# A change to a kernel

A Trainium2 kernel in Tile. Each change is traced through the code before it is run; then its result is given, and at the end why.

## The inputs

From the reference program:

~~~python
D_MODEL = 1024
BATCH = 1
SEQ = 512
DEPTH = 2
N_EVEN = (DEPTH + 1) // 2
N_ODD = DEPTH // 2
POOL_WINDOWS = (2, 4, 8, 16)
N_POOL_GROUPS = len(POOL_WINDOWS)
POOL_DIM = D_MODEL // 2
POOL_GROUP = POOL_DIM // N_POOL_GROUPS
HEAD_DIM = 64
N_HEADS = (D_MODEL // 2) // HEAD_DIM
N_KV_HEADS = 2
GQ = N_HEADS // N_KV_HEADS
Q_DIM = N_HEADS * HEAD_DIM
KV_DIM = N_KV_HEADS * HEAD_DIM
WINDOW = 128
BLOCK = 128
ROPE_THETA = 10000.0
MIX_IN_DIM = POOL_DIM + Q_DIM + 2 * KV_DIM
MIX_OUT_DIM = POOL_DIM + Q_DIM
MAX_POS_OFFSET = 1024
SSM_EXPAND = 2
SSM_D_INNER = SSM_EXPAND * D_MODEL
SSM_HEAD_DIM = 64
SSM_HEADS = SSM_D_INNER // SSM_HEAD_DIM
SSM_GROUPS = 8
SSM_STATE = 128
SSM_CONV = 4
SSM_CHUNK = 128
SSM_CONV_DIM = SSM_D_INNER + 2 * SSM_GROUPS * SSM_STATE
SSM_IN_DIM = SSM_D_INNER + SSM_CONV_DIM + SSM_HEADS
D_FF = 2816
FFN_CONV = 3
NORM_EPS = 1e-6
SSM_NORM_EPS = 1e-5
kernel_name = "hybrid_pool_swa_ssd_convffn"
~~~

The reference program's inputs, by name, type and shape:

~~~text
x: float32 [1, 512, 1024]
positions: int32 [1, 512]
norm_mix: float32 [2, 1024]
norm_ffn: float32 [2, 1024]
norm_final: float32 [1024]
mix_w_in: float32 [1, 1024, 1280]
pool_w: float32 [1, 4, 128, 128]
pool_scale: float32 [1, 512]
attn_sinks: float32 [1, 8]
mix_w_out: float32 [1, 1024, 1024]
ssm_w_in: float32 [1, 1024, 6176]
ssm_conv_w: float32 [1, 4, 4096]
ssm_conv_b: float32 [1, 4096]
ssm_dt_bias: float32 [1, 32]
ssm_A_log: float32 [1, 32]
ssm_D: float32 [1, 32]
ssm_norm: float32 [1, 2048]
ssm_w_out: float32 [1, 2048, 1024]
ffn_w_up: float32 [2, 1024, 5632]
ffn_conv_w: float32 [2, 3, 5632]
ffn_conv_b: float32 [2, 5632]
ffn_w_down: float32 [2, 2816, 1024]
~~~

## The kernel

This version passes the check below. Parts that the changes do not touch are left out, as marked.

~~~python
import math
from contextlib import ExitStack
import numpy as np
import concourse.bacc as bacc
import concourse.bass as bass
import concourse.tile as tile
from concourse import mybir
from concourse._compat import with_exitstack
from concourse.bass_utils import run_bass_kernel_spmd
F32 = mybir.dt.float32
F32R = mybir.dt.float32r
I32 = mybir.dt.int32
# ... lines 13 to 17 left out
P = 128
T = 512
NB = T // P
D = 1024
KD = D // P
# ... lines 23 to 26 left out
GROUPS = 8
POOL_WINDOWS = (2, 4, 8, 16)
EPS = 1e-6
SSM_EPS = 1e-5
C_NMIX = 0
C_NFFN = 16
C_NFIN = 32
C_PSC = 40
C_FW = 44
C_FB = C_FW + 2 * 3 * 44
C_SW = C_FB + 2 * 44
C_SB = C_SW + 4 * 32
C_SNW = C_SB + 32
C_SD = C_SNW + 16
NPAR = C_SD + 16
K_ID = 0
K_TRI = 128
K_ONE = 256
K_MASK = 384
K_INVF = 640
K_CNT = 641
# ... lines 48 to 54 stand in the diff
PI_C2 = 0.0019350051879882812
PI_C3 = 3.0199159795074593e-07
PI_LIM = 3.1415925
@with_exitstack
def trunk_kernel(ctx: ExitStack, tc: tile.TileContext, io):
    nc = tc.nc
    V, A, G, PE = nc.vector, nc.scalar, nc.gpsimd, nc.tensor
    cp = ctx.enter_context(tc.tile_pool(name="cp", bufs=1))
    wp = ctx.enter_context(tc.tile_pool(name="wp", bufs=2))
    sp = ctx.enter_context(tc.tile_pool(name="sp", bufs=2))
    tp = ctx.enter_context(tc.tile_pool(name="tp", bufs=2))
    pp = ctx.enter_context(tc.tile_pool(name="pp", bufs=2, space=PSUM))
    dp = ctx.enter_context(tc.tile_pool(name="dp", bufs=1, space=DRAM))
    uid = [0]
    def nm(s):
        uid[0] += 1
        return f"{s}{uid[0]}"
    def at(tag="A", dt=F32R):
        return sp.tile([P, T], dt, tag="A", name=nm("a"), bufs=16)
    def ct(dt=F32):
        return sp.tile([P, T], dt, tag="C", name=nm("c"), bufs=16)
    def bt(dt=F32R):
        return sp.tile([P, 4, T], dt, tag="B", name=nm("b"), bufs=4)
    def t2(tag, bufs, dt=F32):
        return tp.tile([P, T], dt, tag=tag, name=nm(tag), bufs=bufs)
    def mm():
        return pp.tile([P, T], F32, tag="mm", name=nm("mm"), bufs=4)
    def aux():
        return pp.tile([P, T], F32, tag="aux", name=nm("ax"), bufs=2)
    def yps2():
        return pp.tile([P, 2, T], F32, tag="yp", name=nm("yp"), bufs=1)
    x = cp.tile([P, KD, T], F32, name="x")
    par = cp.tile([P, NPAR], F32, name="par")
    con = cp.tile([P, NCON], F32, name="con")
    row = cp.tile([P, 72], F32, name="row")
    nc.sync.dma_start(par[:, :C_NFFN], io["par"][:, :C_NFFN])
    nc.sync.dma_start(x[:, 0, :], io["xT"][:, 0, :])
    idle = t2("sq", 2)
    V.memset(idle[:], 1.0)
    first = tp.tile([P, 1], F32, tag="first", name="first", bufs=1)
    V.memset(first[:], 1.0)
    A.activation(first[:], first[:], AF.Copy)
    ips = aux()
    for _ in range(WARMUP):
        PE.matmul(ips[:], lhsT=idle[:, P : 2 * P], rhs=idle[:], start=True, stop=True)
    ident = con[:, K_ID : K_ID + P]
    tri = con[:, K_TRI : K_TRI + P]
    swap = con[:, K_ROT : K_ROT + P]
    ones = con[:, K_ONE : K_ONE + P]
    def pc(c):
        return par[:, c : c + 1]
    def load_split(src, kt=8, cols=P):
        w = wp.tile([P, 8, P], F32, tag="w", name=nm("w"), bufs=3)
        h = wp.tile([P, 8, P], F32R, tag="wh", name=nm("wh"), bufs=3)
        l = wp.tile([P, 8, P], F32R, tag="wl", name=nm("wl"), bufs=3)
        nc.sync.dma_start(w[:, :kt, :cols], src)
        A.activation(h[:, :kt, :cols], w[:, :kt, :cols], AF.Copy)
        V.tensor_tensor(out=l[:, :kt, :cols], in0=w[:, :kt, :cols],
                        in1=h[:, :kt, :cols].bitcast(F32), op=ALU.subtract)
        return h, l
    def gemm(ps, ws, kt, rh, rl, first=True, last=True, ts=slice(0, T)):
        h, l = ws
        for k in range(kt):
# ... lines 118 to 123 stand in the diff
                               op0=ALU.mult, op1=ALU.subtract)
    class Stat:
        def __init__(self, count, width=T, lanes=(G,), late=0):
            self.n, self.w, self.lanes, self.late = 0, width, lanes, count - late
            self.parts = []
        def add(self, src):
            w = self.w
            lane = self.n % len(self.lanes)
            self.n += 1
            if len(self.parts) <= lane or self.n > self.late:
                sq = t2("X" if self.n > self.late + 1 else "sacc", 2)
                A.activation(sq[:, :w], src, AF.Square)
                self.parts.append(sq)
            else:
# ... lines 138 to 145 stand in the diff
                    PE.matmul(ps[:, c : c + 1], lhsT=part[:, c * P : (c + 1) * P], rhs=ones[:, 0:1],
                              start=i == 0, stop=i == len(self.parts) - 1)
            sm = tp.tile([P, 4, NB], F32, tag="rt", name=nm("rt"), bufs=2)
            v, s, r, q = (sm[:, i, :nb] for i in range(4))
            V.tensor_scalar(v, ps[:, 0:nb], 1.0 / dim, eps, op0=ALU.mult, op1=ALU.add)
            A.activation(s, v, AF.Sqrt)
            V.reciprocal(r, s)
# ... lines 153 to 167 stand in the diff
        def split(self, k):
            h, l = at(), at()
            split_scaled(x[:, k, :], pc(self.wcol0 + k), h[:], l[:])
            self.hs.append(h[:])
            self.ls.append(l[:])
        def square(self, k):
            self.stat.add(x[:, k, :])
        def tile(self, k):
            self.split(k)
            self.square(k)
    def add_residual(n, ps, rb=None):
        if rb is not None:
            t = t2("p", 3)
            V.tensor_tensor(out=t[:], in0=ps[:], in1=rb[:], op=ALU.mult)
            V.tensor_tensor(out=x[:, n, :], in0=x[:, n, :], in1=t[:], op=ALU.add)
        else:
            V.tensor_tensor(out=x[:, n, :], in0=ps[:], in1=x[:, n, :], op=ALU.add)
    def scaled(ps, rb, out):
        V.tensor_tensor(out=out, in0=ps, in1=rb[:], op=ALU.mult)
    def conv(src, dst, taps, b):
        A.activation(dst, src, AF.Identity, scale=pc(taps[-1]), bias=pc(b))
        for s in range(1, len(taps)):
            V.scalar_tensor_tensor(out=dst[:, s:], in0=src[:, : T - s], scalar=pc(taps[-1 - s]),
                                   in1=dst[:, s:], op0=ALU.mult, op1=ALU.add)
    def finish_out(down, nj, kh, kl):
        H = T // 2
        warm = tp.tile([P, 1], F32, tag="warm", name="warm", bufs=1)
        A.activation(warm[:], ones[:, 0:1], AF.Sqrt)
        ws = []
        for n in range(KD):
            w = wp.tile([P, 8, P], F32, tag="w", name=nm("w"), bufs=3)
            nc.sync.dma_start(w[:, :nj, :], down[n])
            hl = []
            for q in range(2):
                h, l = ((ct(F32R) if n >= KD // 2 else at()).rearrange("p (k m) -> p k m", k=4) for _ in range(2))
                wq = w[:, 4 * q : 4 * q + 4, :]
                A.activation(h, wq, AF.Copy)
                V.tensor_tensor(out=l, in0=wq, in1=h.bitcast(F32), op=ALU.subtract)
                hl.append((h, l))
            ws.append(hl)
        def run(ts):
            w = ts.stop - ts.start
            stat = Stat(KD, w, late=1)
            for n in range(KD):
                ps = mm()
                for q in range(2):
                    gemm(ps[:, :w], ws[n][q], 4, kh[4 * q :], kl[4 * q :], first=q == 0, last=q == 1, ts=ts)
                V.tensor_tensor(out=x[:, n, ts], in0=ps[:, :w], in1=x[:, n, ts], op=ALU.add)
                stat.add(x[:, n, ts])
            return stat
        body, rest = slice(0, H), slice(H, T)
        rb, _ = run(body).finish(D, EPS)
        stat = run(rest)
        for k in range(KD):
            V.scalar_tensor_tensor(out=x[:, k, body], in0=x[:, k, body], scalar=pc(C_NFIN + k),
                                   in1=rb[:, :H], op0=ALU.mult, op1=ALU.mult)
            nc.sync.dma_start(io["out"][k * P : (k + 1) * P, body], x[:, k, body])
        os = [tp.tile([P, 4, H], F32, tag="X", name=nm("o"), bufs=2) for _ in range(2)]
        for k in range(KD):
            A.activation(os[k // 4][:, k % 4, :], x[:, k, rest], AF.Copy, scale=pc(C_NFIN + k))
        pb, _ = stat.finish(D, EPS, copy=False)
        out = io["out"].rearrange("(k p) t -> p k t", p=P)
        for k in range(0, KD, 2):
            o = os[k // 4][:, k % 4 : k % 4 + 2, :]
            V.tensor_tensor(out=o, in0=o, in1=pb[:, :H].unsqueeze(1).to_broadcast([P, 2, H]), op=ALU.mult)
            nc.sync.dma_start(out[:, k : k + 2, rest], o)
    def ffn(layer, cur, nxt):
        rb, _ = cur.stat.finish(D, EPS)
        up, down = io["wup"], io["wdn"]
        for part, (j0, nj) in enumerate(FF_PARTS):
            kh, kl = [], []
            if part % 2 == 0 and layer == 0 or part % 2 == 1 and layer == 1:
                for j in range(nj):
                    kh.append(ct(F32R)[:])
                    kl.append(ct(F32R)[:])
            else:
                for q in range((nj + 3) // 4):
                    h4, l4 = bt(), bt()
                    for i in range(min(4, nj - 4 * q)):
                        kh.append(h4[:, i, :])
                        kl.append(l4[:, i, :])
            for jj in range(nj):
                j = j0 + jj
                cc = []
                for half in range(2):
                    f = half * NF + j
                    ws = load_split(up[layer, f])
                    ps = mm()
                    gemm(ps[:], ws, KD, cur.hs, cur.ls)
                    p = t2("p", 3)
                    scaled(ps[:], rb, p[:])
                    c = t2("acc", 3)
                    w0 = C_FW + layer * 132 + f
                    conv(p[:], c[:], (w0, w0 + 44, w0 + 88), C_FB + layer * 44 + f)
                    cc.append(c)
                u, g = cc
                A.activation(g[:], g[:], AF.Silu)
                V.tensor_tensor(out=u[:], in0=u[:], in1=g[:], op=ALU.mult)
                A.activation(kh[jj], u[:], AF.Copy)
                V.tensor_tensor(out=kl[jj], in0=u[:], in1=kh[jj].bitcast(F32), op=ALU.subtract)
            if part == len(FF_PARTS) - 1 and nxt is None:
                finish_out(down[layer, :, :, j0 : j0 + nj, :], nj, kh, kl)
                return
            for n in range(KD):
                ws = load_split(down[layer, n, :, j0 : j0 + nj, :], nj)
                ps = mm()
                gemm(ps[:], ws, nj, kh, kl)
# ... lines 275 to 281 stand in the diff
        phase, shift, sign = (con[:, K_PH + i : K_PH + i + 1] for i in range(3))
        V.tensor_copy(ang[:], pos[:])
        V.tensor_scalar(ang[:], ang[:], con[:, K_INVF : K_INVF + 1], 0.0, op0=ALU.mult, op1=ALU.add)
        V.tensor_scalar(n[:], ang[:], INV2PI, phase, op0=ALU.mult, op1=ALU.add)
        V.tensor_scalar(n[:], n[:], MAGIC, MAGIC, op0=ALU.add, op1=ALU.subtract)
        V.scalar_tensor_tensor(out=r[:], in0=n[:], scalar=-PI_C1, in1=ang[:], op0=ALU.mult, op1=ALU.add)
        V.scalar_tensor_tensor(out=r[:], in0=n[:], scalar=-PI_C2, in1=r[:], op0=ALU.mult, op1=ALU.add)
        V.scalar_tensor_tensor(out=r[:], in0=n[:], scalar=-PI_C3, in1=r[:], op0=ALU.mult, op1=ALU.add)
# ... lines 290 to 295 stand in the diff
            t = t2("L", 3)
            for head in range(2):
                nc.sync.dma_start(t[64 * head : 64 * head + 64, :], r[64 * half : 64 * half + 64, :])
            res.append(t)
        return res
# ... lines 301 to 331 stand in the diff
                G.tensor_copy(dst[:, :sh], src[:, :sh])
                G.tensor_tensor(out=dst[:, sh:], in0=src[:, sh:], in1=src[:, : T - sh], op=ALU.add)
# ... lines 334 to 381 stand in the diff
            V.tensor_tensor(out=es, in0=row[:, 64:72], in1=m, op=ALU.subtract)
            A.activation(es, es, AF.Exp)
            for i in range(8):
                si = sms[i][:, k0:]
                A.activation(si, si, AF.Exp, bias=neg[:, i : i + 1], accum_out=l[:, i : i + 1])
            V.tensor_tensor(out=l, in0=l, in1=es, op=ALU.add)
            V.reciprocal(r, l)
# ... lines 389 to 435 stand in the diff
        nc.sync.dma_start(wd[:], io["wdt"])
        wn = par[:, C_NMIX + 8 : C_NMIX + 16].unsqueeze(2).to_broadcast([P, KD, NH])
        V.tensor_tensor(out=wd[:], in0=wd[:], in1=wn, op=ALU.mult)
        dfm = mm()
        for k in range(KD):
            q = slice(k % 4 * NH, k % 4 * NH + NH)
            PE.matmul(dfm[q, :], lhsT=wd[:, k, :], rhs=x[:, k, :], start=k < 4, stop=k >= 4)
        dfs = t2("p", 3)
        A.activation(dfs[:], dfm[:], AF.Copy)
        dps = aux()
        for c in range(NB):
            PE.transpose(dps[:, c * P : (c + 1) * P], dfs[:, c * P : (c + 1) * P], ident)
        sd = cp.tile([P, 7, P], F32, name="sd")
        dt, av, acs, dec, dbc, e1, e2 = (sd[:, i, :] for i in range(7))
        def v3(a):
            return a.rearrange("p (c h) -> p c h", h=NH)
        V.reduce_sum(v3(dt), dps.rearrange("p (c q h) -> p c h q", c=NB, q=4), axis=AX.X)
        V.tensor_tensor(out=v3(dt), in0=v3(dt), in1=rt.unsqueeze(2).to_broadcast([P, NB, NH]), op=ALU.mult)
        V.tensor_tensor(out=v3(dt), in0=v3(dt), in1=row[:, 0:NH].unsqueeze(1).to_broadcast([P, NB, NH]),
                        op=ALU.add)
        A.activation(e1, dt, AF.Abs)
        A.activation(e1, e1, AF.Exp, scale=-1.0)
        V.tensor_scalar(e2, e1, 2.0, 0.0, op0=ALU.add, op1=ALU.add)
        V.reciprocal(e2, e2)
        V.tensor_tensor(out=e1, in0=e1, in1=e2, op=ALU.mult)
        V.tensor_tensor(out=e2, in0=e1, in1=e1, op=ALU.mult)
        V.tensor_scalar(av, e2, 1.0 / 17.0, 0.0, op0=ALU.mult, op1=ALU.add)
        for d in (15.0, 13.0, 11.0, 9.0, 7.0, 5.0, 3.0):
            V.scalar_tensor_tensor(out=av, in0=av, scalar=1.0 / d, in1=e2, op0=ALU.add, op1=ALU.mult)
        V.scalar_tensor_tensor(out=av, in0=av, scalar=1.0, in1=e1, op0=ALU.add, op1=ALU.mult)
        V.tensor_scalar(e1, dt, 0.0, 0.0, op0=ALU.max, op1=ALU.add)
        V.scalar_tensor_tensor(out=dt, in0=av, scalar=2.0, in1=e1, op0=ALU.mult, op1=ALU.add)
        ea = tp.tile([P, NH], F32, tag="ea", name="ea", bufs=1)
        A.activation(ea[:], row[:, NH : 2 * NH], AF.Exp)
        V.scalar_tensor_tensor(out=v3(av), in0=v3(dt), scalar=-1.0,
                               in1=ea[:].unsqueeze(1).to_broadcast([P, NB, NH]), op0=ALU.mult, op1=ALU.mult)
        ps = aux()
        PE.matmul(ps[:, 0:P], lhsT=tri, rhs=av, start=True, stop=True)
        PE.matmul(ps[:, P : 2 * P], lhsT=ones, rhs=av, start=True, stop=True)
        PE.matmul(ps[:, 2 * P : 3 * P], lhsT=av, rhs=tri, start=True, stop=True)
        V.tensor_copy(acs, ps[:, 0:P])
        V.tensor_tensor(out=dec, in0=ps[:, P : 2 * P], in1=acs, op=ALU.subtract)
        A.activation(dec, dec, AF.Exp)
        A.activation(dbc, ps[:, P : 2 * P], AF.Exp)
# ... lines 480 to 482 left out
        stat = Stat(16)
        y4 = [bt(F32) for _ in range(4)]
        yv = [y4[i // 4][:, i % 4, :] for i in range(16)]
        def project(t):
            ws = load_split(io["wsi"][t])
            ps = mm()
            gemm(ps[:], ws, KD, cur.hs, cur.ls)
            return ps
        def project_conv(t, dst):
            ps = project(t)
            p = t2("p", 3)
            scaled(ps[:], rb, p[:])
            c = t - 16
            conv(p[:], dst, tuple(C_SW + 32 * i + c for i in range(4)), C_SB + c)
            A.activation(dst, dst, AF.Silu)
        for g in range(GROUPS):
            zs, xs = [], []
            for i in range(2):
                ps = project(2 * g + i)
                z = ct()
                scaled(ps[:], rb, z[:])
                A.activation(z[:], z[:], AF.Silu)
# ... lines 505 to 512 left out
            pb = aux()
# ... lines 514 to 517 left out
            X = tp.tile([P, NB, 4, 64], F32, tag="X", name=nm("X"), bufs=2)
            XD = tp.tile([P, 3, 4, 64], F32, tag="XD", name=nm("XD"), bufs=1)
            dt4, dec4 = (v3(a)[:, :, 4 * g : 4 * g + 4].unsqueeze(3) for a in (dt, dec))
            for t in range(2):
# ... lines 522 to 524 left out
                hs = slice(2 * t, 2 * t + 2)
                V.tensor_tensor(out=X[:, :, hs, :], in0=px.rearrange("p (c h d) -> p c h d", c=NB, h=2),
                                in1=dt4[:, :, hs, :].to_broadcast([P, NB, 2, 64]), op=ALU.mult)
            G.tensor_tensor(out=XD[:], in0=X[:, 0:3], in1=dec4[:, 0:3].to_broadcast([P, 3, 4, 64]),
                            op=ALU.mult)
            pcb = aux()
            for c in range(NB):
                cs = slice(c * P, (c + 1) * P)
                PE.matmul(pcb[:, cs], lhsT=Bt[:, cs], rhs=Ct[:, cs], start=True, stop=True)
            cb = ct()
            V.tensor_tensor(out=cb.rearrange("p (c l) -> p c l", c=NB),
                            in0=pcb.rearrange("p (c l) -> p c l", c=NB),
                            in1=tri.unsqueeze(1).to_broadcast([P, NB, P]), op=ALU.mult)
            Y2 = yps2()
            Y = [Y2[:, t, :] for t in range(2)]
            prev = None
            for c in range(NB):
                cs = slice(c * P, (c + 1) * P)
                h0 = c * NH + 4 * g
                R = tp.tile([P, 4, P], F32, tag="R", name=nm("R"), bufs=3)
                nc.sync.dma_start(R[:], scr[h0 : h0 + 4, :].partition_broadcast(P))
                L = tp.tile([P, 4, P], F32, tag="L", name=nm("L"), bufs=3)
                for r in range(4):
                    V.tensor_scalar(L[:, r, :], R[:, r, :], acs[:, h0 + r : h0 + r + 1], 0.0,
                                    op0=ALU.subtract, op1=ALU.min)
                A.activation(L[:], L[:], AF.Exp)
                V.tensor_tensor(out=L[:], in0=L[:], in1=cb[:, cs].unsqueeze(1).to_broadcast([P, 4, P]),
                                op=ALU.mult)
                if c:
                    A.activation(R[:], R[:], AF.Exp)
                    G.tensor_tensor(out=R[:], in0=R[:], in1=Ct[:, cs].unsqueeze(1).to_broadcast([P, 4, P]),
                                    op=ALU.mult)
                yr = [Y2[(r % 2) * 64 : (r % 2) * 64 + 64, r // 2, cs] for r in range(4)]
                for r in range(4):
                    PE.matmul(yr[r], lhsT=X[:, c, r, :], rhs=L[:, r, :], start=True, stop=c == 0)
                if c:
                    for r in range(4):
                        PE.matmul(yr[r], lhsT=prev[:, r, :], rhs=R[:, r, :], start=False, stop=True)
                if c < NB - 1:
                    pst = aux()[:, :256].rearrange("p (r d) -> p r d", r=4)
                    PE.matmul(pst, lhsT=Bk[:, cs], rhs=XD[:, c], start=True, stop=True)
                    new = tp.tile([P, 4, 64], F32, tag="S", name=nm("S"), bufs=3)
                    if c == 0:
                        V.tensor_copy(new[:], pst)
                    else:
                        for r in range(4):
                            V.scalar_tensor_tensor(out=new[:, r, :], in0=prev[:, r, :],
                                                   scalar=dbc[:, h0 + r : h0 + r + 1], in1=pst[:, r, :],
                                                   op0=ALU.mult, op1=ALU.add)
                    prev = new
            for t in range(2):
                f = 2 * g + t
                V.scalar_tensor_tensor(out=yv[f], in0=xs[t][:], scalar=pc(C_SD + f), in1=Y[t],
                                       op0=ALU.mult, op1=ALU.add)
                V.tensor_tensor(out=yv[f], in0=yv[f], in1=zs[t][:], op=ALU.mult)
                stat.add(yv[f])
        kh, kl = [], []
        for f in range(16):
            h, l = (at(), at()) if f < 8 else (ct(F32R), ct(F32R))
            split_scaled(yv[f], pc(C_SNW + f), h[:], l[:])
            kh.append(h[:])
            kl.append(l[:])
        rb2 = None
        for n in range(KD):
            ps = mm()
            for half in range(2):
                ws = load_split(io["wso"][n, :, 8 * half : 8 * half + 8, :])
                gemm(ps[:], ws, 8, kh[8 * half :], kl[8 * half :], first=half == 0, last=half == 1)
            if rb2 is None:
                rb2, _ = stat.finish(2 * D, SSM_EPS)
# ... lines 595 to 631 stand in the diff
def _constants():
    c = np.zeros((P, NCON), np.float32)
    i = np.arange(P)
    c[:, K_ID : K_ID + P] = np.eye(P)
    c[:, K_TRI : K_TRI + P] = i[:, None] <= i[None, :]
    c[:, K_ROT : K_ROT + P] = np.eye(P)[i ^ 32]
    c[:, K_PH] = np.where(i < 64, 0.25, 0.0)
    c[:, K_PH + 1] = np.where(i < 64, 0.5 * math.pi, 0.0)
    c[:, K_PH + 2] = np.where((i >= 64) & (i % 64 < 32), -1.0, 1.0)
    c[:, K_ONE : K_ONE + P] = 1.0
    rel = i[:, None] + P - np.arange(2 * P)[None, :]
    c[:, K_MASK : K_MASK + 256] = np.where((rel >= 0) & (rel < P), 0.0, -1e30)
    inv = (10000.0 ** (-np.arange(0, 64, 2) / 64.0)).astype(np.float32)
    c[:, K_INVF] = inv[i % 32]
    t = np.arange(16)
    for g, w in enumerate(POOL_WINDOWS):
        c[:, K_CNT + 16 * g : K_CNT + 16 * (g + 1)] = w / np.minimum(t + 1, w)
    return c
def _tiled(w):
    k, n = w.shape
    return np.ascontiguousarray(w.reshape(k // P, P, n // P, P).transpose(2, 1, 0, 3))
def _cols(v):
    return v.reshape(-1, P).T
def _layout(i):
    i = {k: np.asarray(v) for k, v in i.items()}
    a = {}
    a["xT"] = np.ascontiguousarray(i["x"][0].T.reshape(KD, P, T).transpose(1, 0, 2))
    a["pos"] = np.ascontiguousarray(i["positions"].reshape(1, T))
# ... lines 660 to 662 left out
    a["wmi"] = _tiled(i["mix_w_in"][0][:, cols])
    wmo = _tiled(i["mix_w_out"][0][np.concatenate([np.arange(512), 512 + qcols])])
    a["wmo"] = np.ascontiguousarray(wmo.reshape(4, 2, P, 2, 4, P).transpose(3, 0, 2, 1, 4, 5).reshape(2, 4, P, 8, P))
    a["poolw"] = np.ascontiguousarray(i["pool_w"][0].transpose(1, 0, 2))
    wsi = i["ssm_w_in"][0]
    a["wsi"] = _tiled(wsi[:, : 6144])
    a["wdt"] = np.ascontiguousarray(wsi[:, 6144:].reshape(KD, P, NH).transpose(1, 0, 2))
# ... lines 670 to 672 left out
    par = [_cols(i["norm_mix"]), _cols(i["norm_ffn"]), _cols(i["norm_final"]), _cols(i["pool_scale"]),
           _cols(i["ffn_conv_w"]), _cols(i["ffn_conv_b"]), _cols(i["ssm_conv_w"]), _cols(i["ssm_conv_b"]),
           _cols(i["ssm_norm"]), _cols(np.repeat(i["ssm_D"].reshape(-1), 64))]
    a["par"] = np.ascontiguousarray(np.concatenate(par, axis=1))
    a["row"] = np.concatenate([i["ssm_dt_bias"].reshape(-1), i["ssm_A_log"].reshape(-1),
                               i["attn_sinks"].reshape(-1)]).reshape(1, 72)
    a["con"] = _constants()
    return a
def kernel(**inputs):
    arrays = _layout(inputs)
    nc = bacc.Bacc("TRN2", target_bir_lowering=False, num_devices=1)
    io = {k: nc.dram_tensor(k, v.shape, mybir.dt.from_np(v.dtype), kind="ExternalInput").ap()
          for k, v in arrays.items()}
    io["out"] = nc.dram_tensor("out", (D, T), F32, kind="ExternalOutput").ap()
    with tile.TileContext(nc, schedule_with_timeline_sim=True) as tc:
        trunk_kernel(tc, io)
    r = run_bass_kernel_spmd(nc, [arrays], core_ids=[0])
    return np.ascontiguousarray(r.results[0]["out"].T)[None]
~~~

## The check

Each version is built for the chip and then run in the instruction-level simulator with its race detector on. The run must end, and the outputs must be finite and agree with the reference within bounds. A version can fail by a data race, a semaphore race, a deadlock, NaN or inf, wrong values, a read of memory that it has not written, or a refusal by the build. The simulator fills memory that was never written with NaN and refuses most reads of bytes that still belong to an earlier tile. Tile gives a tile its slot at its first write; tiles of one tag take their slots in the order in which the code first writes them, while other ready work may be reordered; a deadlock over slots is found when the kernel is built. The race detector takes semaphore waits and drains, with what follows from them, as order. Queue order serves between TensorE's matmuls and transposes, except in the row-tile case below; on another engine it does not order a compute instruction's write after an earlier compute instruction's read, whatever the distance. It also counts as data races, when nothing orders them, two engines on one PSUM bank and 32-partition quadrant, reads included; two matmuls from different row tiles of one tiling mode into one bank and quadrant; and two Pool instructions in which different Q7 cores both read or both write the same 16 partitions, the cores being counted from each operand's start partition. A wait on an engine's compute instruction covers its earlier compute instructions. Most reads of SBUF or PSUM bytes last written under another tensor's name are refused, padding included.

## Change 1, to the kernel above

~~~diff
--- before.py
+++ after.py
@@ -48,7 +48,12 @@
 K_PH = K_CNT + 64
 K_ROT = K_PH + 3
 NCON = K_ROT + P
+PE_ENGINE = mybir.EngineType.PE
 WARMUP = 3
+HURRY = 3000
+SCORES_AT = ((56, 62), (66, 70), (75, 79), (88, 92))
+ATTEND_AT = ((84,), (95, 98), (102, 105), (108, 111))
+POOL_AT = (89, 85, 81, 76)
 INV2PI = 1.0 / (2.0 * math.pi)
 MAGIC = 12582912.0
 PI_C1 = 6.28125
@@ -118,6 +123,39 @@
             PE.matmul(ps, lhsT=h[:, k, :], rhs=rh[k][:, ts], start=first and k == 0, stop=False)
             PE.matmul(ps, lhsT=h[:, k, :], rhs=rl[k][:, ts], start=False, stop=False)
             PE.matmul(ps, lhsT=l[:, k, :], rhs=rh[k][:, ts], start=False, stop=last and k == kt - 1)
+    class Line:
+        def __init__(self, start=0):
+            self.n, self.steps, self.sides = start, [], []
+        def product(self, ws, kt, hs, ls, done, part=lambda w: w):
+            got = {}
+            def step(k):
+                if k == 0:
+                    got["ps"], got["ws"] = mm(), [part(w) for w in ws()]
+                gemm(got["ps"][:], [w[:, k : k + 1, :] for w in got["ws"]], 1, hs[k:], ls[k:],
+                     first=k == 0, last=k == kt - 1)
+                if k == kt - 1:
+                    done(got["ps"])
+            self.steps += [(lambda k=k: step(k)) for k in range(kt)]
+        def at(self, pos, fn):
+            self.sides.append((pos, len(self.sides), fn))
+        def run(self):
+            todo = sorted(self.sides, key=lambda s: s[:2])
+            for i, step in enumerate(self.steps):
+                while todo and todo[0][0] <= self.n + i:
+                    todo.pop(0)[2]()
+                step()
+            for _, _, fn in todo:
+                fn()
+    def ahead(loads):
+        ready = []
+        def more():
+            if loads:
+                ready.append(loads.pop(0)())
+        more()
+        def take():
+            more()
+            return ready.pop(0)
+        return take
     def split_scaled(src, wcol, h, l):
         A.activation(h, src, AF.Copy, scale=wcol)
         V.scalar_tensor_tensor(out=l, in0=src, scalar=wcol, in1=h.bitcast(F32),
@@ -138,8 +176,8 @@
                 sq, acc = t2("sq", 2), self.parts[lane]
                 A.activation(sq[:, :w], src, AF.Square)
                 self.lanes[lane].tensor_tensor(out=acc[:, :w], in0=acc[:, :w], in1=sq[:, :w], op=ALU.add)
-        def finish(self, dim, eps, copy=True):
-            w, nb = self.w, self.w // P
+        def sums(self, dim, eps):
+            nb = self.w // P
             ps = aux()
             for c in range(nb):
                 for i, part in enumerate(self.parts):
@@ -153,15 +191,21 @@
             V.scalar_tensor_tensor(out=q, in0=r, scalar=-0.5, in1=r, op0=ALU.mult, op1=ALU.mult)
             V.tensor_tensor(out=q, in0=q, in1=v, op=ALU.mult)
             V.scalar_tensor_tensor(out=r, in0=q, scalar=1.5, in1=r, op0=ALU.add, op1=ALU.mult)
+            return r
+        def spread(self, r, copy=True):
+            w, nb = self.w, self.w // P
             pb = aux()
             for c in range(nb):
                 PE.matmul(pb[:, c * P : (c + 1) * P], lhsT=r[:, c : c + 1].to_broadcast([P, P]), rhs=ident,
                           start=True, stop=True)
             if not copy:
-                return pb, r
+                return pb
             rb = t2("rb", 1)
             A.activation(rb[:, :w], pb[:, :w], AF.Copy)
-            return rb, r
+            return rb
+        def finish(self, dim, eps, copy=True):
+            r = self.sums(dim, eps)
+            return self.spread(r, copy), r
     class Next:
         def __init__(self, wcol0, lanes=(G,)):
             self.wcol0, self.stat, self.hs, self.ls = wcol0, Stat(KD, lanes=lanes), [], []
@@ -275,7 +319,7 @@
                 add_residual(n, ps)
                 if part == len(FF_PARTS) - 1:
                     nxt.tile(n)
-    def rope_tables(rb):
+    def rope_angles():
         pos = t2("p", 3, I32)
         nc.sync.dma_start(pos[:], io["pos"].partition_broadcast(P))
         ang, n, r = t2("acc", 3), t2("p", 3), t2("L", 3)
@@ -290,6 +334,8 @@
         V.tensor_scalar(r[:], r[:], shift, PI_LIM, op0=ALU.add, op1=ALU.min)
         V.tensor_scalar(r[:], r[:], -PI_LIM, 0.0, op0=ALU.max, op1=ALU.add)
         A.activation(r[:], r[:], AF.Sin, scale=sign)
+        return r
+    def rope_tables(r, rb):
         V.tensor_tensor(out=r[:], in0=r[:], in1=rb[:], op=ALU.mult)
         res = []
         for half in range(2):
@@ -301,31 +347,50 @@
     def mixer(cur, nxt, first_ps):
         poolw = tp.tile([P, 4, P], F32, tag="R", name="poolw", bufs=3)
         nc.sync.dma_start(poolw[:], io["poolw"])
-        rb, rt = cur.stat.finish(D, EPS)
         hp, lp, ha, la = bt(), bt(), bt(), bt()
-        def project(t):
-            if t < len(first_ps):
-                return first_ps[t]
-            ps = mm()
-            gemm(ps[:], load_split(io["wmi"][t]), KD, cur.hs, cur.ls)
-            return ps
-        def unrotated(t):
-            ps = project(t)
+        line = Line(2 * KD)
+        take = ahead([lambda t=t: load_split(io["wmi"][t]) for t in (2, 3, 4, 5, 9, 8, 7, 6)]
+                     + [lambda h=h, n=n: load_split(io["wmo"][h, n]) for h in range(2) for n in range(4)])
+        scale, tables, ub, po = {}, [], {}, {}
+        def unrotated(ps):
             f, s = ct(), ct()
             A.activation(f[:], ps[:], AF.Copy)
             for b in range(4):
                 G.dma_start(s[32 * b : 32 * b + 32, :], f[32 * (b ^ 1) : 32 * (b ^ 1) + 32, :])
             return f, s
         def rotate(f, s):
+            cos, sin = tables
             G.tensor_tensor(out=f[:], in0=f[:], in1=cos[:], op=ALU.mult)
             V.tensor_tensor(out=s[:], in0=s[:], in1=sin[:], op=ALU.mult)
             V.tensor_tensor(out=f[:], in0=f[:], in1=s[:], op=ALU.add)
-            return f
-        def pool(g, w):
-            ps = project(6 + g)
-            ub = ct()
-            scaled(ps[:], rb, ub[:])
-            src = ub
+        raw = [unrotated(first_ps[0])]
+        vf, vt = t2("p", 3), ct()
+        A.activation(vf[:], first_ps[1][:], AF.Copy)
+        angles = rope_angles()
+        def sums():
+            scale["rt"] = cur.stat.sums(D, EPS)
+        def spread():
+            scale["rb"] = cur.stat.spread(scale["rt"])
+            tables.extend(rope_tables(angles, scale["rb"]))
+            rotate(*raw[0])
+        def values():
+            pv = aux()
+            for c in range(NB):
+                PE.transpose(pv[:, c * P : (c + 1) * P], vf[:, c * P : (c + 1) * P], ident)
+            for c in range(NB):
+                A.activation(vt[:, c * P : (c + 1) * P], pv[:, c * P : (c + 1) * P], AF.Copy,
+                             scale=scale["rt"][:, c : c + 1])
+        def query(ps):
+            raw.append(unrotated(ps))
+            if tables:
+                rotate(*raw[-1])
+            else:
+                late.append(raw[-1])
+        late = []
+        def pooled(g, ps):
+            ub[g] = ct()
+            scaled(ps[:], scale["rb"], ub[g][:])
+            src = ub[g]
             for m in range(g + 1):
                 sh = 1 << m
                 dst = t2("acc", 3)
@@ -334,48 +399,38 @@
                 src = dst
             V.tensor_tensor(out=src[:, :16], in0=src[:, :16],
                             in1=con[:, K_CNT + 16 * g : K_CNT + 16 * (g + 1)], op=ALU.mult)
-            V.scalar_tensor_tensor(out=ub[:], in0=src[:], scalar=1.0 / w, in1=ub[:],
+            V.scalar_tensor_tensor(out=ub[g][:], in0=src[:], scalar=1.0 / POOL_WINDOWS[g], in1=ub[g][:],
                                    op0=ALU.mult, op1=ALU.subtract)
-            po = aux()
-            PE.matmul(po[:], lhsT=poolw[:, g, :], rhs=ub[:], start=True, stop=True)
-            split_scaled(po[:], pc(C_PSC + g), hp[:, g, :], lp[:, g, :])
-        raw = [unrotated(0)]
-        ps = project(1)
-        vf, vt = t2("p", 3), ct()
-        A.activation(vf[:], ps[:], AF.Copy)
-        raw += [unrotated(t) for t in range(2, 6)]
-        cos, sin = rope_tables(rb)
-        k, *q = [rotate(*r) for r in raw]
-        for g in range(2):
-            pool(g, POOL_WINDOWS[g])
-        pv = aux()
-        for c in range(NB):
-            PE.transpose(pv[:, c * P : (c + 1) * P], vf[:, c * P : (c + 1) * P], ident)
-        for c in range(NB):
-            A.activation(vt[:, c * P : (c + 1) * P], pv[:, c * P : (c + 1) * P], AF.Copy, scale=rt[:, c : c + 1])
+        def pool_map(g):
+            ps = aux()
+            PE.matmul(ps[:], lhsT=poolw[:, g, :], rhs=ub[g][:], start=True, stop=True)
+            split_scaled(ps[:], pc(C_PSC + g), hp[:, g, :], lp[:, g, :])
         mask = con[:, K_MASK : K_MASK + 256]
-        def scores(n):
+        blocks = []
+        def scores(n, jj):
+            if jj == 0:
+                blocks.append(({}, tp.tile([P, 5, 8], F32, tag="st", name=nm("st"), bufs=3)))
+            sms, st = blocks[n]
             k0 = 0 if n else P
             keys = slice(n * P + k0 - P, (n + 1) * P)
-            sms = {}
-            st = tp.tile([P, 5, 8], F32, tag="st", name=nm("st"), bufs=3)
-            for jj in range(2):
-                ss = [mm().rearrange("p (j k) -> p j k", j=2) for _ in range(2)]
+            ss = yps2().rearrange("p s (j k) -> p s j k", j=2)
+            for j in range(2):
+                for p in range(2):
+                    rows = slice(64 * p, 64 * p + 64)
+                    PE.matmul(ss[:, p, j, k0:], lhsT=raw[1 + 2 * jj + j][0][rows, n * P : (n + 1) * P],
+                              rhs=raw[0][0][rows, keys], start=True, stop=True)
+            for p in range(2):
+                sm = ct().rearrange("p (j k) -> p j k", j=2)
                 for j in range(2):
-                    for p in range(2):
-                        rows = slice(64 * p, 64 * p + 64)
-                        PE.matmul(ss[p][:, j, k0:], lhsT=q[2 * jj + j][rows, n * P : (n + 1) * P],
-                                  rhs=k[rows, keys], start=True, stop=True)
-                for p in range(2):
-                    sm = ct().rearrange("p (j k) -> p j k", j=2)
-                    for j in range(2):
-                        i = 4 * p + 2 * jj + j
-                        V.tensor_tensor_reduce(out=sm[:, j, k0:], in0=ss[p][:, j, k0:], in1=mask[:, k0:],
-                                               scale=0.125, scalar=row[:, 64 + i : 65 + i], op0=ALU.add,
-                                               op1=ALU.max, accum_out=st[:, 0, i : i + 1])
-                        sms[i] = sm[:, j, :]
-            return sms, st
-        def soften(n, sms, st):
+                    i = 4 * p + 2 * jj + j
+                    V.tensor_tensor_reduce(out=sm[:, j, k0:], in0=ss[:, p, j, k0:], in1=mask[:, k0:],
+                                           scale=0.125, scalar=row[:, 64 + i : 65 + i], op0=ALU.add,
+                                           op1=ALU.max, accum_out=st[:, 0, i : i + 1])
+                    sms[i] = sm[:, j, :]
+            if jj:
+                soften(n)
+        def soften(n):
+            sms, st = blocks[n]
             k0 = 0 if n else P
             m, neg, l, es, r = (st[:, i, :] for i in range(5))
             V.tensor_scalar(neg, m, -1.0, 0.0, op0=ALU.mult, op1=ALU.add)
@@ -389,47 +444,73 @@
             for i in range(8):
                 si = sms[i][:, k0:]
                 G.tensor_scalar(si, si, r[:, i : i + 1], 0.0, op0=ALU.mult, op1=ALU.add)
-        def attend(n, sms):
-            k0 = 0 if n else P
+        def turn(n, i):
+            c0 = (0 if n else P) + i * P
+            pt = yps2()
+            for h in range(8):
+                PE.transpose(pt[:, h // 4, (h % 4) * P : (h % 4 + 1) * P], blocks[n][0][h][:, c0 : c0 + P], ident)
+            pT = tp.tile([P, 2, T], F32, tag="X", name=nm("pT"), bufs=2)
+            with tc.high_priority(offset=HURRY):
+                A.activation(pT[:], pt[:], AF.Copy)
+            po[n, i] = pT
+        def weigh(n, i):
             kbs = ([n - 1] if n else []) + [n]
-            o = aux()
-            for i, kb in enumerate(kbs):
-                c0 = k0 + i * P
-                pt = yps2()
-                for h in range(8):
-                    PE.transpose(pt[:, h // 4, (h % 4) * P : (h % 4 + 1) * P], sms[h][:, c0 : c0 + P], ident)
-                pT = tp.tile([P, 2, T], F32, tag="X", name=nm("pT"), bufs=2)
-                A.activation(pT[:], pt[:], AF.Copy)
-                for p in range(2):
-                    PE.matmul(o[p * 64 : p * 64 + 64, :], lhsT=vt[:, kb * P + p * 64 : kb * P + p * 64 + 64],
-                              rhs=pT[:, p, :], start=i == 0, stop=i == len(kbs) - 1)
+            if i == 0:
+                po[n] = aux()
+            o, kb = po[n], kbs[i]
+            for p in range(2):
+                PE.matmul(o[p * 64 : p * 64 + 64, :], lhsT=vt[:, kb * P + p * 64 : kb * P + p * 64 + 64],
+                          rhs=po[n, i][:, p, :], start=i == 0, stop=i == len(kbs) - 1)
+            if i < len(kbs) - 1:
+                return
             o4 = o.rearrange("p (j t) -> p j t", j=4)
             hh, ll = ha[:, :, n * P : (n + 1) * P], la[:, :, n * P : (n + 1) * P]
-            A.activation(hh, o4, AF.Copy)
-            V.tensor_tensor(out=ll, in0=o4, in1=hh.bitcast(F32), op=ALU.subtract)
-        def out_half(half, n2, h, l):
-            ws = load_split(io["wmo"][half, n2])
-            for i in range(2):
-                ps = mm()
-                gemm(ps[:], [w[:, 4 * i : 4 * i + 4, :] for w in ws], 4,
-                     [h[:, j, :] for j in range(4)], [l[:, j, :] for j in range(4)])
-                add_residual(2 * n2 + i, ps)
-                if half:
-                    nxt.tile(2 * n2 + i)
-        blocks = [scores(0)]
-        for n in range(NB):
-            if n + 1 < NB:
-                blocks.append(scores(n + 1))
-            soften(n, *blocks[n])
-            if n:
-                attend(n - 1, blocks[n - 1][0])
-        attend(NB - 1, blocks[NB - 1][0])
-        for g in range(2, 4):
-            pool(g, POOL_WINDOWS[g])
-        for n2 in range(4):
-            out_half(0, n2, hp, lp)
-        for n2 in range(4):
-            out_half(1, n2, ha, la)
+            with tc.high_priority(offset=HURRY):
+                A.activation(hh, o4, AF.Copy)
+                V.tensor_tensor(out=ll, in0=o4, in1=hh.bitcast(F32), op=ALU.subtract)
+        for j in range(4):
+            line.product(take, KD, cur.hs, cur.ls, query)
+        for g in range(3, -1, -1):
+            line.product(take, KD, cur.hs, cur.ls, lambda ps, g=g: pooled(g, ps))
+        pair, first = {}, {}
+        def out_ws(half, n):
+            if n % 2 == 0:
+                pair[half] = take()
+            return [w[:, n % 2 * 4 : n % 2 * 4 + 4, :] for w in pair[half]]
+        def first_step(j, n):
+            if j == 3:
+                first[n] = mm(), out_ws(0, n)
+            ps, ws = first[n]
+            gemm(ps[:], [w[:, j : j + 1, :] for w in ws], 1, [hp[:, j, :]], [lp[:, j, :]], first=j == 3, last=j == 0)
+            if j == 0:
+                add_residual(n, ps)
+        line.steps += [(lambda j=j, n=n: first_step(j, n)) for j in range(3, -1, -1) for n in range(4)]
+        for n in range(4, KD):
+            line.product(lambda n=n: out_ws(0, n), 4, [hp[:, j, :] for j in range(4)],
+                         [lp[:, j, :] for j in range(4)], lambda ps, n=n: add_residual(n, ps))
+        def last(n, ps):
+            add_residual(n, ps)
+            nxt.tile(n)
+        for n in range(KD):
+            line.product(lambda n=n: out_ws(1, n), 4, [ha[:, j, :] for j in range(4)],
+                         [la[:, j, :] for j in range(4)], lambda ps, n=n: last(n, ps))
+        def rotate_late():
+            for r in late:
+                rotate(*r)
+        line.at(22, sums)
+        line.at(34, values)
+        line.at(36, spread)
+        line.at(36, rotate_late)
+        for n, places in enumerate(SCORES_AT):
+            for jj, pos in enumerate(places):
+                line.at(pos, lambda n=n, jj=jj: scores(n, jj))
+        for g, pos in enumerate(POOL_AT):
+            line.at(pos, lambda g=g: pool_map(g))
+        for n, places in enumerate(ATTEND_AT):
+            for i, pos in enumerate(places):
+                line.at(pos, lambda n=n, i=i: turn(n, i))
+                line.at(pos + 3, lambda n=n, i=i: weigh(n, i))
+        line.run()
     def ssm(cur, nxt):
         rb, rt = cur.stat.finish(D, EPS)
         wd = wp.tile([P, KD, NH], F32, tag="w", name="wd", bufs=3)
@@ -595,37 +676,38 @@
             add_residual(n, ps, rb2)
             nxt.tile(n)
     st = [Next(C_NMIX), Next(C_NFFN), Next(C_NMIX + 8), Next(C_NFFN + 8)]
-    raw, halves, first_ps = [], [], [mm(), mm()]
-    for t in range(2):
-        raw.append(wp.tile([P, 8, P], F32, tag="w", name=nm("w"), bufs=3))
-        halves.append([wp.tile([P, 8, P], F32R, tag=tag, name=nm(tag), bufs=3) for tag in ("wh", "wl")])
-    for k in range(KD):
-        if k:
-            nc.sync.dma_start(x[:, k, :], io["xT"][:, k, :])
-        if k in (0, 1, 3, 4):
-            i = (0, 1, 3, 4).index(k)
-            t, ks = i % 2, slice(4 * (i // 2), 4 * (i // 2) + 4)
-            nc.sync.dma_start(raw[t][:, ks, :], io["wmi"][t][:, ks, :])
-    for k in range(KD):
-        if k % 4 == 0:
-            ks = slice(k, k + 4)
+    with tc.manual_schedule(engines={PE_ENGINE}):
+        raw, halves, first_ps = [], [], [mm(), mm()]
+        for t in range(2):
+            raw.append(wp.tile([P, 8, P], F32, tag="w", name=nm("w"), bufs=3))
+            halves.append([wp.tile([P, 8, P], F32R, tag=tag, name=nm(tag), bufs=3) for tag in ("wh", "wl")])
+        for k in range(KD):
+            if k:
+                nc.sync.dma_start(x[:, k, :], io["xT"][:, k, :])
+            if k in (0, 1, 3, 4):
+                i = (0, 1, 3, 4).index(k)
+                t, ks = i % 2, slice(4 * (i // 2), 4 * (i // 2) + 4)
+                nc.sync.dma_start(raw[t][:, ks, :], io["wmi"][t][:, ks, :])
+        for k in range(KD):
+            if k % 4 == 0:
+                ks = slice(k, k + 4)
+                for t in range(2):
+                    (h, l), w = halves[t], raw[t]
+                    if t:
+                        A.activation(h[:, ks, :], w[:, ks, :], AF.Copy)
+                    else:
+                        V.tensor_copy(h[:, ks, :], w[:, ks, :])
+                    V.tensor_tensor(out=l[:, ks, :], in0=w[:, ks, :], in1=h[:, ks, :].bitcast(F32), op=ALU.subtract)
+            st[0].split(k)
             for t in range(2):
-                (h, l), w = halves[t], raw[t]
-                if t:
-                    A.activation(h[:, ks, :], w[:, ks, :], AF.Copy)
-                else:
-                    V.tensor_copy(h[:, ks, :], w[:, ks, :])
-                V.tensor_tensor(out=l[:, ks, :], in0=w[:, ks, :], in1=h[:, ks, :].bitcast(F32), op=ALU.subtract)
-        st[0].split(k)
-        for t in range(2):
-            gemm(first_ps[t][:], [w[:, k : k + 1, :] for w in halves[t]], 1, st[0].hs[k:], st[0].ls[k:],
-                 first=k == 0, last=k == KD - 1)
-    for k in range(KD):
-        st[0].square(k)
-    nc.sync.dma_start(con[:], io["con"])
-    nc.sync.dma_start(par[:, C_NFFN:], io["par"][:, C_NFFN:])
-    nc.sync.dma_start(row[:], io["row"].partition_broadcast(P))
-    mixer(st[0], st[1], first_ps)
+                gemm(first_ps[t][:], [w[:, k : k + 1, :] for w in halves[t]], 1, st[0].hs[k:], st[0].ls[k:],
+                     first=k == 0, last=k == KD - 1)
+        for k in range(KD):
+            st[0].square(k)
+        nc.sync.dma_start(con[:], io["con"])
+        nc.sync.dma_start(par[:, C_NFFN:], io["par"][:, C_NFFN:])
+        nc.sync.dma_start(row[:], io["row"].partition_broadcast(P))
+        mixer(st[0], st[1], first_ps)
     ffn(0, st[1], st[2])
     ssm(st[2], st[3])
     ffn(1, st[3], None)
~~~

### Trace

1. Hunks in order.
 - Constants: `SCORES_AT`, `ATTEND_AT`, `POOL_AT`, `HURRY`, `PE_ENGINE`.
 - `Line` and `ahead`: the PE steps of the mixer with side work at positions; tags `mm`, `w`, `wh`, `wl`.
 - `Stat.finish` is split into `sums` (tags `aux`, `rt`) and `spread` (`aux`, `rb`).
 - `rope_tables` is split into `rope_angles` (`p`, `acc`, `L`) and a scaling part.
 - Mixer front: `raw`, `vt`, `ub` in tag `C`; `vf` in `p`.
 - Pool and scores: `pool_map` in `aux`; scores move from `mm` to `yps2()`, tag `yp`, bufs=1; `sm` in `C`; `st` bufs=3.
 - `attend` becomes `turn` (`yp`, `X`) and `weigh` (`aux`).
 - Output products: `first_step`, `out_ws`, `last`.
 - Main: the same start code and `mixer` under `tc.manual_schedule(engines={PE_ENGINE})`.

2. Positions. `Line(2 * KD)` starts at 16.
 - Four queries take 16..47, with `done` in steps 23, 31, 39, 47.
 - `for g in range(3, -1, -1)` gives pool 3 at 48..55, pool 2 at 56..63, pool 1 at 64..71, pool 0 at 72..79.
 - `first_step` takes 80..95 (j=3 at 80..83, j=0 at 92..95), n=4..7 take 96..111, and half 1 takes 112..143.
 - Sides run before the step of their position, by `while todo and todo[0][0] <= self.n + i`.

3. Are the weights matched to the products? The loads go t=2,3,4,5 and then 9,8,7,6, which equals 6+g for g=3,2,1,0. The `wmo` loads go by half and then n2, and `if n % 2 == 0: pair[half] = take()` takes eight of them. The slice `n % 2 * 4` is the old `4 * i`. In `first_step`, o0 and o1 stay held until 92..95 while o2 is loaded ahead: three tiles against bufs=3. At 96, o3 takes o0's slot, free after steps 92 and 93. This closes.

4. Does each pool half exist before its product reads it? `POOL_AT` puts g=3 at 76, g=2 at 81, g=1 at 85 and g=0 at 89; their first readers stand at 80, 84, 88 and 92. The accumulation starts with `first=j == 3` and ends with `last=j == 0`, four `mm` tiles in four banks. No two groups share a bank, so the zero region that the Trainium skill's PSUM page describes does no harm. Closed.

5. Are the statistics and rope tables ready in time? `sums` runs at 22, `values` at 34, `spread` at 36, then `rotate_late` at 36. `late` then holds the queries of steps 23 and 31; those of 39 and 47 find `tables` filled. Pool 3 reads `scale["rb"]` in step 55. Tag `p` holds `vf`, `pos`, `n`: three. Tag `L` holds `r` and two tables: three. Closed.

6. Can the two row tiles of the scores collide? `ss[:, p, j, k0:]` puts rows 0..63 (p=0) in the first 2 KiB and rows 64..127 (p=1) in the second, so each row tile has its own bank. The `turn` transposes use the same tile slot only after its readers have released it. Closed on collisions, but the slot itself needs following.

7. Slots of tag `yp`: one. In code order its tiles are scores(0,0) at 56, (0,1) at 62, (1,0) at 66, (1,1) at 70, (2,0) at 75, (2,1) at 79, then `turn(0,0)` at 84. Each needs the previous tile released. For a scores tile that means the four `V.tensor_tensor_reduce` have read it, each writing `sm[:, j, k0:]`, and `sm` is `ct()`: tag `C`, bufs=16.

8. Slots of tag `C`, counting only tiles that cannot be released yet.
 - After step 47: k and four q tiles (`raw[i][0]`) are needed by scores(3,1) at 92, and `vt` by the last `weigh`: 6. The five `s` tiles go back after `rotate`.
 - Step 55: `ub[3]`, 7.
 - Scores 56 and 62: two `sm` each, 11.
 - Step 63: `ub[2]`, 12.
 - Scores 66 and 70: 16.
 - Step 71: `ub[1]` needs a seventeenth.
 
 Is there a release? `pool_map(3)` at 76 reads `ub[3]` and frees it. PE can reach it: scores(2,0) at 75 needs only the `yp` tile of (1,1), whose two `sm` fitted. So `ub[1]` gets that slot, and 16 are live again: 6 + 8 `sm` + `ub[2]` + `ub[1]`.

9. Next in tag order are the two `sm` of scores(2,0). What can free them? `ub[2]` goes at `pool_map(2)`, position 81, and block 0's `sm` only at `PE.transpose(pt[...], blocks[n][0][h][...])` in `turn(0,0)`, position 84. With PE in code order, scores(2,1) at 79 stands before both. Its matmuls need the single `yp` slot, which is held until scores(2,0) is reduced, which needs the two `sm` slots. That is a cycle: `sm` of (2,0) → `pool_map(2)` → PE behind scores(2,1) → `yp` → reduce of (2,0) → `sm`.

10. Does the cycle depend on what `manual_schedule` does, whose body is not printed? Suppose PE work could move. `pool_map(2)` and `pool_map(1)` could then run early, freeing both `ub` slots, and the `sm` of (2,0) fit: 6 + 8 + 2 = 16. The `sm` of (2,1) bring 18. The only remaining release is block 0's tiles by `turn(0,0)`. Its `pt = yps2()` comes after the `yp` tile of (2,1) in the tag's order, and that tile is released only by the reduces that need these `sm`. The cycle stands without the PE order too.

11. Does the count contradict the earlier code, which also wrote scores(2) before attend(0)? There the scores used `mm().rearrange(...)`, bufs=4, and attend(0) had `yp` to itself. Attend(0)'s transposes could therefore go ahead of the waiting scores(2) and release four `sm`. The old order relied on that freedom; the change removes it by moving scores into `yp` and, by its name, by fixing PE order. The count agrees.

12. Could a `C` tile be released earlier? `soften` works in place on `sms`, and `G.tensor_scalar(si, si, ...)` releases nothing. `raw[1..4]` are read for n=2 and n=3 as well. `ub[g]` is reused in place, and the sums use `acc`. No release was missed.

13. Remaining places. `aux`, bufs=2: `po[1]` lives 98..101, `po[2]` 105..108, `po[3]` 111..114, never two beside a pool map after 89. `X`, bufs=2: `pT` of (1,0) is used at 98 just before `turn(1,1)`. `st`, bufs=3: block 3 starts at 88, after `soften(0)`. `A`: the sixteen `st[0]` tiles are free after step 79. Operands keep legal memories: `G` touches only SBUF. Nothing here fails sooner.

14. Weighing. One fault is found, met on every schedule: tag `C` needs 18 slots of 16 before `turn(0,0)` can get the single `yp` slot. Slots are assigned while the kernel is built, so the forecast is a deadlock reported there, before any value is computed. The residual doubt is a builder refusal over the new context managers, for which no printed line gives a reason.

Verdict before the run: it deadlocks (chance of passing: 4 in 100).

### Result

The version deadlocked.

~~~text
DeadlockException: Deadlock detected!
Tile w182_1059 (needed by I-1062, InstDMACopy from kernel.py::115) is waiting for a slot of tag 'w' of pool 'wp' (bufs=3); all of that tag's slots are held by w140_786, w159_919, w169_982.
Tile c125_703 (needed by I-704, InstCustomDveAnt from kernel.py::426) is waiting for a slot of tag 'C' of pool 'sp' (bufs=16); all of that tag's slots are held by c100_553, c101_583, c111_615, c112_618, c114_638, c115_641, c116_671, c42_234, c45_242, c56_302, c62_340, c73_410, c79_451, c92_514, c93_517, c99_550.
Tile wh141_787 (needed by I-790, InstActivation from kernel.py::116) is waiting for a slot of tag 'wh' of pool 'wp' (bufs=3); all of that tag's slots are held by wh107_598, wh121_683, wh135_769.
Tile yp128_725 (needed by I-726, InstMatmult from kernel.py::420) is waiting for a slot of tag 'yp' of pool 'pp' (bufs=1); all of that tag's slots are held by yp124_698.
If the tiles on a line above must be live at the same time, raise bufs= for their tag or give some of them another tag.
  line 769, in kernel: with tile.TileContext(nc, schedule_with_timeline_sim=True) as tc:
~~~

## Trying a fix

Steps 8 to 10 found it: the full tag 'C' (bufs=16) stops c125_703 of scores(2,0), which keeps yp124_698, for which yp128_725 of scores(2,1) waits. `turn(0, 0)` at 84 must come before position 75, not merely before 79.

~~~diff
--- before.py
+++ after.py
@@ -53,5 +53,5 @@
 HURRY = 3000
 SCORES_AT = ((56, 62), (66, 70), (75, 79), (88, 92))
-ATTEND_AT = ((84,), (95, 98), (102, 105), (108, 111))
+ATTEND_AT = ((74,), (95, 98), (102, 105), (108, 111))
 POOL_AT = (89, 85, 81, 76)
 INV2PI = 1.0 / (2.0 * math.pi)
~~~

At 74, block 0 gives back four slots; `ub[1]` and scores(2,0) make 15, and scores(2,1) reaches 16 after `pool_map(3)`. `ub[0]` waits for the pool map at 81. Scores(3,0) waits for that at 89, then frees two q tiles, so scores(3,1) reaches exactly 16. `po[0]` takes the second `aux` slot at 77, beside `pool_map(3)`. No space is added; the zero margin and faults hidden behind the deadlock are the risk. Chance of passing: 84 in 100.

The patched version read memory that it had not written, or went out of bounds.

~~~text
RuntimeError: Attempt to read data for sbuf tensor b37_226 (id: 45) accessed memory that's partially uninitialized
~~~

### A second try, on top of the first

The deadlock of the first try is gone, and a fault that it hid now shows. The message names only tile b37_226. Counting the `nm` calls up to `hp, lp, ha, la = bt(), bt(), bt(), bt()` gives b35 to b38, so b37 is `ha`. Half 0 ends at 111, and the first product of half 1 reads whole rows `ha[:, j, :]` at 112. `ATTEND_AT` puts turn(3,1) at 111 and its `weigh` at 111 + 3 = 114, and that call alone writes columns 384 to 511 of `ha` and `la`. Steps 112 and 113 thus read them unwritten. The change's table is at fault. The last `weigh` must stand at 112 or before, since sides run before the step of their position. Every pool map, score and earlier `weigh` already precedes its reader.

~~~diff
--- before.py
+++ after.py
@@ -53,5 +53,5 @@
 HURRY = 3000
 SCORES_AT = ((56, 62), (66, 70), (75, 79), (88, 92))
-ATTEND_AT = ((74,), (95, 98), (102, 105), (108, 111))
+ATTEND_AT = ((74,), (95, 98), (102, 105), (106, 109))
 POOL_AT = (89, 85, 81, 76)
 INV2PI = 1.0 / (2.0 * math.pi)
~~~

Block 3 now turns at 106 and 109 and is weighed at 109 and 112, before step 112. In `X`, `pT` of (2,1) and (3,0) fill both slots until the `weigh` at 108, before turn(3,1) needs one. `po[2]` opens at 105 and `po[3]` at 109, within two `aux` slots. Each turn still follows scores(3,1) at 92. The remaining risk is a race or wrong values that neither earlier run could reach. Chance of passing: 85 in 100.

The patched version passed the check.

The runs confirm both moves: the first ended the deadlock, the second the unwritten read. They settle no count; nothing was run on a chip. The patch cures both faults and gives up 10 positions before `turn(0, 0)` and 2 before block 3's turns. `pos + 1` for the last `weigh` would also reach 112. "Must come before position 75" holds only with the other positions and tags unchanged. "Each turn still follows scores(3,1) at 92" is false: `turn(0, 0)` stands at 74. The first try's count for block 3 is also false: the matmuls of `scores(3,0)` are the last readers of two q tiles and need no `sm`, so they free those slots before its `sm` are written. With `ub[0]` live that makes 15, with no wait for the pool map at 89. The matmuls of `scores(3,1)` likewise free k and the other two q tiles, so its `sm` reach 13, not 16. The margin is zero at scores(1,1) and again at scores(2,1).

## Why change 1 failed

The deciding rule of the deadlock, stated under "The check", is that tiles of one tag are first written in code order and take their slots at that write. Before the change `mm` with four slots carried the scores and left `yp` to `attend`.

The deadlock hid a second fault. Tile orders a read after the writes that the code has already made. A write that the code makes only later cannot supply it, and a matmul's read of memory not yet written is refused. A side's position is thus its place in the code, and each tile part needs its writer before its first reader. Before the change `attend(NB - 1, blocks[NB - 1][0])` stood ahead of every `out_half(1, n2, ha, la)`, so both operands were whole. Fixed numbers in `ATTEND_AT` replaced that order.

In the deadlocked version no program exists, so nothing reaches a chip.

The trace in hindsight. Steps 8 and 9 decided the first result, and step 10 holds without a fixed PE order. One detail of step 8 is off: `scores(3,1)` at 92 reads k and only the last two q tiles, while the first two have their last read in `scores(3,0)` at 88. Both places stand behind `turn(0,0)` at 84, so the count of six is unchanged. Step 11 leans partly on a name, "by its name, by fixing PE order"; step 10 had already made that unnecessary. The result settles step 14's doubt about a builder refusal over the new context managers. The trace did not foresee the waits on `w` and `wh`, which likely follow from the stopped PE.

The trace missed the second fault, though it printed both numbers: half 1 from 112 in step 2, and `po[3]` until 114 in step 13. Step 4 compared writer and reader for the pool half only. Step 14's "One fault is found" was therefore short by one, and the patched version needed both entries of `ATTEND_AT` moved.

To carry over. When a change moves tiles onto a one-slot tag or reorders producers and releases, count the live tiles of each tag at the first write that must precede a release, and check whether that release itself needs the one-slot tag. Where positions come from a table, also compare the last write of each operand, offsets such as `pos + 3` included, with its first read.
